# A change to a kernel

A Trainium2 kernel in raw Bass. Each change is traced through the code before it is run; then its result is given, and at the end why.

## The inputs

From the reference program:

~~~python
D_MODEL = 1024
BATCH = 1
SEQ = 256
DEPTH = 1
DEC_BATCH = 1
DEC_SEQ = 1024
PAST_LEN = 128
GRID_W = 64
RW_HEAD = 64
RW_HEADS = D_MODEL // RW_HEAD
RW_WIDTH = RW_HEADS * RW_HEAD
W_RANK = 64
A_RANK = 64
G_RANK = 128
DECAY_SCALE = math.exp(-0.5)
GN_EPS = 64e-5
ATT_HEAD = 128
ATT_Q_HEADS = D_MODEL // ATT_HEAD
ATT_KV_HEADS = 2
ATT_GROUP = ATT_Q_HEADS // ATT_KV_HEADS
ATT_Q = ATT_Q_HEADS * ATT_HEAD
ATT_KV = ATT_KV_HEADS * ATT_HEAD
Q_BLOCK = 128
ROPE_THETA = 10000.0
RMS_EPS = 1e-6
N_BRANCH = 2
D_FF = 4 * D_MODEL
LN_EPS = 1e-5
ALPHA = (2 * DEPTH) ** 0.25
BETA = (8 * DEPTH) ** -0.25
RW_SPLIT = [RW_WIDTH, RW_WIDTH, RW_WIDTH, 2 * W_RANK, 2 * A_RANK, G_RANK]
RW_COLS = sum(RW_SPLIT)
IN_SPLIT = [RW_COLS, ATT_Q, ATT_KV, ATT_KV, N_BRANCH * D_MODEL]
IN_COLS = sum(IN_SPLIT)
kernel_name = 'hybrid_rwkv7_axial_gqa_encoder'
_drawn_inputs = setup_inputs
def setup_inputs(seed: int = 0) -> dict:
    key = jax.random.key(seed)
    ks = iter(jax.random.split(key, 40))
    f32 = jnp.float32
    def nrm(shape, scale):
        return jax.random.normal(next(ks), shape, f32) * scale
    def unif(shape, lo, hi):
        return jax.random.uniform(next(ks), shape, f32, lo, hi)
    L, C, D = DEPTH, RW_WIDTH, D_MODEL
    return {
        'x_prompt': nrm((BATCH, SEQ, D), 1.0),
        'x_sample': nrm((DEC_BATCH, DEC_SEQ, D), 1.0),
        'w_in': nrm((L, D, IN_COLS), D ** -0.5),
        'rw_mu_prev': unif((L, RW_COLS), 0.0, 0.5),
        'rw_mu_next': unif((L, RW_COLS), 0.0, 0.5),
        'rw_w0': nrm((L, 2, C), 0.5) - 1.0,
        'rw_w_up': nrm((L, 2, W_RANK, C), 0.5 * W_RANK ** -0.5),
        'rw_a0': nrm((L, 2, C), 0.5),
        'rw_a_up': nrm((L, 2, A_RANK, C), 0.5 * A_RANK ** -0.5),
        'rw_g_up': nrm((L, G_RANK, C), G_RANK ** -0.5),
        'rw_k_k': 0.85 + nrm((L, C), 0.1),
        'rw_k_a': 1.0 + nrm((L, C), 0.1),
        'rw_r_k': nrm((L, C), 0.1),
        'rw_gn_g': 1.0 + nrm((L, C), 0.1),
        'rw_gn_b': nrm((L, C), 0.01),
        'q_norm': 1.0 + nrm((L, ATT_HEAD), 0.1),
        'k_norm': 1.0 + nrm((L, ATT_HEAD), 0.1),
        'w_proj_rwkv': nrm((L, C, D), BETA * C ** -0.5),
        'w_proj_attn': nrm((L, ATT_Q, D), BETA * ATT_Q ** -0.5),
        'w_out': nrm((L, D, D), BETA * D ** -0.5),
        'ln1_g': 1.0 + nrm((L, D), 0.1),
        'ln1_b': nrm((L, D), 0.01),
        'w_ff1': nrm((L, D, D_FF), BETA * D ** -0.5),
        'w_ff2': nrm((L, D_FF, D), BETA * D_FF ** -0.5),
        'ln2_g': 1.0 + nrm((L, D), 0.1),
        'ln2_b': nrm((L, D), 0.01),
    }
def setup_inputs(seed=0):
    import zlib
    import numpy as np
    out = dict(_drawn_inputs(seed))
    spreads = {}
    factors = {'rw_w0': 2.805,
     'rw_w_up': 8.0,
     'rw_a0': 2.978,
     'rw_a_up': 4.452,
     'rw_k_k': 22.137,
     'rw_k_a': 4.955,
     'rw_gn_g': 6.171,
     'rw_gn_b': 64.0,
     'q_norm': 8.0,
     'k_norm': 8.0,
     'w_proj_attn': 3.366,
     'ln1_b': 5.453,
     'ln2_b': 5.646}
    for name, (base, spread) in spreads.items():
        noise = np.random.default_rng([zlib.crc32(name.encode()), seed]).standard_normal(out[name].shape)
        drawn = base * np.exp(spread * noise) if base else spread * noise
        out[name] = __import__('jax').numpy.asarray(drawn.astype(out[name].dtype))
    for name, factor in factors.items():
        out[name] = (out[name] * factor).astype(out[name].dtype)
    return out
~~~

## The kernel

This version passes the check below. Parts that the changes do not touch are left out, as marked.

~~~python
import math
from contextlib import ExitStack
import concourse.bass as bass
from concourse import mybir
F32 = mybir.dt.float32
ALU = mybir.AluOpType
ACT = mybir.ActivationFunctionType
AX = mybir.AxisListType
D = 1024
KT = D // 128
SEQ_S, SEQ_P = 1024, 256
T = SEQ_S + SEQ_P
SPANS = [(0, 512), (512, 512), (1024, 256)]
PAIRS = 8
CH = 64
# ... lines 16 to 20 left out
QH, KVH, HD = 8, 2, 128
ATT_SCALE = HD ** -0.5
FFN = 8
B_R, B_K, B_V, B_LOW, B_Q, B_AK, B_AV, B_GATE = 0, 8, 16, 24, 27, 35, 37, 39
# ... lines 25 to 31 left out
NCONST = C_CEN + 64
(P_MP, P_MN, P_W0, P_A0, P_KK, P_KA, P_RK, P_GG, P_GB) = (0, 3, 6, 8, 10, 11, 12, 13, 14)
P_OM, P_OKA = 15, 18
NPAIR = 15
G_MP, G_MN, G_QK, G_L1G, G_L1B, G_L2G, G_L2B = 0, 3, 6, 16, 24, 32, 40
NGLOB = 48
G_OM = 48
def dense_block(pe, ps, bank, w, act):
    for j, (t0, n) in enumerate(SPANS):
        for k in range(KT):
            last = pe.matmul(ps[:, bank + j, 0:n], w[:, 128 * k:128 * k + 128], act[:, k, t0:t0 + n],
                             start=(k == 0), stop=(k == KT - 1))
    return last
# ... lines 45 to 50 left out
    for j, (t0, n) in enumerate(SPANS):
        last = pe.matmul(ps[:, bank + j, 0:n], lhsT, src[:, t0:t0 + n], start=True, stop=True)
    return last
class Chain:
    def __init__(self, eng, sem, base=0):
        self.eng, self.sem, self.base, self.n = eng, sem, base, 0
    def __call__(self, ins):
        self.n += 1
        ins.then_inc(self.sem, 1)
    def sync(self):
        self.eng.wait_ge(self.sem, self.base + self.n)
    def then(self, ins):
        self(ins)
        self.sync()
class Stage:
    def __init__(self, nc, tag):
        self.nc, self.tag, self.ctx, self.used = nc, tag, ExitStack(), []
    def __enter__(self):
        self.ctx.__enter__()
        return self
    def __exit__(self, *a):
        self.ctx.__exit__(*a)
        self.nc.clear_and_free_semaphores(self.used)
        self.nc.all_engine_barrier()
    def sb(self, name, *shape):
        return self.ctx.enter_context(self.nc.sbuf_tensor(f"{self.tag}_{name}", list(shape), F32))
    def psum(self):
        return self.ctx.enter_context(self.nc.psum_tensor(f"{self.tag}_ps", [128, 8, 512], F32))
    def sem(self, name):
        self.used.append(self.nc.alloc_semaphore(f"{self.tag}_{name}"))
        return self.used[-1]
    def sems(self, names):
        return [self.sem(n) for n in names.split()]
    def block(self):
        return self.ctx.enter_context(self.nc.Block())
def set_of(ps, bank):
    return ps[:, bank:bank + 3, :].rearrange("p b n -> p (b n)")[:, 0:T]
def load_stage(nc, hbm, xT, cst, glob):
    with Stage(nc, "ld") as st:
        loaded, = st.sems("loaded")
        om, = st.sems("om")
        block = st.block()
        @block.sync
        def _(sp):
            sp.dma_start(cst[:, :], hbm["consts"]).then_inc(loaded, 16)
            sp.dma_start(glob[:, 0:NGLOB], hbm["glob"]).then_inc(loaded, 16)
            sp.dma_start(xT[:, :, :], hbm["xT"].rearrange("(k p) t -> p k t", p=128)).then_inc(loaded, 16)
            sp.wait_ge(loaded, 48)
        @block.vector
        def _(dve):
            ch = Chain(dve, om)
            dve.wait_ge(loaded, 48)
            ch.then(dve.tensor_tensor(glob[:, G_OM:G_OM + 3], glob[:, G_MP:G_MP + 3], glob[:, G_MN:G_MN + 3], ALU.add))
            ch.then(dve.tensor_scalar(glob[:, G_OM:G_OM + 3], glob[:, G_OM:G_OM + 3], -1.0, 1.0, ALU.mult, ALU.add))
def attention_heads(nc, hbm, xT, cst, glob, qs, qp, ks, kp, vt):
    with Stage(nc, "qk") as st:
# ... lines 107 to 110 left out
        ps = st.psum()
        w_ready = st.sems("w_ready0 w_ready1")
        tab_ready, wv_ready = st.sems("tab_ready wv_ready")
        z_ready, sq_ready, zq_done, stat_ready, rt_ready, zn_ready, rot_ready, xc_ready = st.sems(
# ... lines 115 to 118 left out
        block = st.block()
        @block.sync
        def _(sp):
            for sem in (rot_used, rope_done):
                sp.sem_inc(sem, 1)
            def load(s, head):
                sp.dma_start(w[s][:, :], hbm["w_in"][B_Q + head:B_Q + head + 1, :, :].rearrange("a p n -> (a p) n")
                             if isinstance(head, int) else
                             hbm["w_in"][bass.ds(head + B_Q, 1), :, :].rearrange("a p n -> (a p) n")).then_inc(w_ready[s], 16)
            load(0, 0)
            load(1, 1)
            sp.dma_start(cos[:, :], hbm["cos"]).then_inc(tab_ready, 16)
            sp.dma_start(sin[:, :], hbm["sin"]).then_inc(tab_ready, 16)
            sp.dma_start(wv[:, :, :], hbm["w_in"][B_AV:B_AV + 2, :, :].rearrange("a p n -> p a n")).then_inc(wv_ready, 16)
            with sp.Fori(1, nh // 2, 1) as i:
                for s in range(2):
                    sp.wait_ge(z_ready, i * 2 + (s - 1))
                    load(s, i * 2 + s)
            sp.wait_ge(tab_ready, 32)
# ... lines 138 to 160 left out
        def _(act):
            with act.Fori(0, nh // 2, 1) as i:
                for s in range(2):
                    act.wait_ge(z_ready, i * 2 + s + 1)
                    act.activation(sq[s][:, :], set_of(ps, 3 * s), ACT.Square).then_inc(sq_ready, 1)
                for s in range(2):
                    act.wait_ge(stat_ready, i * 2 + s + 1)
                    act.activation(rt[s][:, :], set_of(ps, 3 * s), ACT.Ln, bias=cst[:, C_EPS:C_EPS + 1],
                                   scale=D / HD).then_inc(ln_done, 1)
                    act.wait_ge(ln_done, i * 2 + s + 1)
                    settle(act, passed)
                    act.activation(rt[s][:, :], rt[s][:, :], ACT.Exp, scale=-0.5).then_inc(rt_ready, 1)
            for t in range(T // 128):
                act.wait_ge(v_ready, t + 1)
                act.activation(vt[:, t, :], ps[:, 6 + t % 2, 0:256], ACT.Copy).then_inc(v_used, 1)
        @block.gpsimd
        def _(pool):
            pool.wait_ge(tab_ready, 32)
            with pool.Fori(0, nh // 2, 1) as i:
                for s in range(2):
                    pool.wait_ge(zn_ready, i * 2 + s + 1)
                    pool.wait_ge(rope_done, i * 4 + 1)
                    pool.tensor_tensor(xc[s][:, :], zq[s][:, :], cos[:, :], ALU.mult).then_inc(xc_ready, 1)
        @block.vector
        def _(dve):
            def heads(i, out_s, out_p, h0):
# ... lines 187 to 194 left out
                for s in range(2):
                    dve.wait_ge(rot_ready, n + s + 1)
                    dve.wait_ge(tab_ready, 32)
                    dve.tensor_tensor(tmp[s][:, :], set_of(ps, 3 * s), sin[:, :], ALU.mult).then_inc(rot_used, 1)
# ... lines 199 to 208 left out
def attention_core(nc, hbm, cst, qs, qp, ks, kp, vt):
    with Stage(nc, "at") as st:
# ... lines 211 to 213 left out
        mx, nm, rs, ri = (st.sb(n, 128, 2) for n in ("mx", "nm", "rs", "ri"))
        ps = st.psum()
        (q_staged, s_ready, nm_ready, exp_done, p_ready, t_ready, pT_dve, pT_act, o_ready, o_done, out_done,
         chain, ri_done) = st.sems("q_staged s_ready nm_ready exp_done p_ready t_ready pT_dve pT_act o_ready o_done out_done chain ri_done")
# ... lines 218 to 220 left out
        block = st.block()
# ... lines 222 to 231 left out
        def _(pool):
            pool.sem_inc(o_done, 2)
            pool.sem_inc(t_ready, 2)
            def stage(run, j, g, c):
                pool.wait_ge(s_ready, g + 1)
                pool.tensor_copy(qt[c][:, :], q_at(run, j)).then_inc(q_staged, 1)
            schedule(pool, stage)
        @block.tensor
        def _(pe):
# ... lines 241 to 257 left out
            def values(run, g, c):
                _, _, t0, kv, nk, _ = run
# ... lines 260 to 282 left out
        def _(act):
            act.sem_inc(exp_done, 1)
            def one(run, j, g, c):
                nk = run[4]
                act.wait_ge(nm_ready, g + 1)
                act.wait_ge(t_ready, g + 1)
                act.activation(p[c][:, 0:nk], ps[:, 2 * c:2 * c + 2, :].rearrange("p b n -> p (b n)")[:, 0:nk], ACT.Exp,
                               bias=nm[:, c:c + 1], scale=ATT_SCALE, accum_out=rs[:, c:c + 1]).then_inc(exp_done, 1)
                act.wait_ge(t_ready, g + 3)
                act.wait_ge(o_ready, g + 1)
                act.activation(pT[c][:, SEQ_S // 2:SEQ_S // 2 + nk // 2], ps[:, 5, 0:nk // 2], ACT.Copy).then_inc(pT_act, 1)
            schedule(act, one)
        @block.vector
        def _(dve):
            def probabilities(run, g, c):
                nk = run[4]
                dve.wait_ge(s_ready, g + 2)
                dve.reduce_max(mx[:, c:c + 1], ps[:, 2 * c:2 * c + 2, :].rearrange("p b n -> p (b n)")[:, 0:nk],
                               AX.X).then_inc(chain, 1)
                dve.wait_ge(chain, g + 1)
                dve.tensor_scalar(nm[:, c:c + 1], mx[:, c:c + 1], -ATT_SCALE, None, ALU.mult).then_inc(nm_ready, 1)
                dve.wait_ge(exp_done, g + 2)
                dve.reciprocal(ri[:, c:c + 1], rs[:, c:c + 1]).then_inc(ri_done, 1)
# ... lines 306 to 330 left out
        def _(sp):
            for sem in (s_ready, pT_dve, pT_act, o_ready):
                sp.sem_inc(sem, 1)
            tiles = sum(r[5] for r in runs)
            sp.wait_ge(o_done, tiles + 2)
            sp.dma_start(hbm["o_att"][:, :, 0:SEQ_S], qs[:, :].rearrange("p (h t) -> p h t", t=SEQ_S)).then_inc(out_done, 16)
            sp.dma_start(hbm["o_att"][:, :, SEQ_S:T], qp[:, :].rearrange("p (h t) -> p h t", t=SEQ_P)).then_inc(out_done, 16)
            sp.wait_ge(out_done, 32)
def shift_mix(dve, ch, out, src, mp, mn):
# ... lines 340 to 385 stand in the diff
        lw = [st.sb(f"lw{i}", 128, 256) for i in range(2)]
        pcs = st.sb("pcs", 128, PAIRS, NPAIR + 5)
        resets = st.sb("resets", 128, GT)
        k, r, v, kh, rs, tq, bon = (st.sb(n, 128, T) for n in ("k", "r", "v", "kh", "rs", "tq", "bon"))
        kt = [st.sb(f"kt{d}", 128, T) for d in range(2)]
        a = [[st.sb(f"a{i}{d}", 128, T) for d in range(2)] for i in range(2)]
        cw = [st.sb(f"cw{d}", 128, T) for d in range(2)]
# ... lines 393 to 395 left out
        ldst = st.sb("ldst", 128, T)
        ps = st.psum()
        KH, R = 2 * CH, 3 * CH
        bones = cst[:, C_BONES:C_BONES + 128]
        w_ready, lw_ready = st.sems("wk_ready wr_ready wv_ready"), st.sems("lw_ready0 lw_ready1")
        pc_ready, om_ready, set_up, pc_chain = st.sems("pc_ready om_ready set_up pc_chain")
        z_s, z_p = st.sems("k_s r_s v_s"), st.sems("k_p r_p v_p")
        own = st.sems("own_k own_r own_v")
        mix_s, mix_p = st.sems("mix_ks mix_rs mix_vs"), st.sems("mix_kp mix_rp mix_vp")
        low_ready, low_done, free6, free7 = st.sems("low_ready low_done free6 free7")
# ... lines 406 to 411 stand in the diff
        def used(bank, p, what):
            names = USES[bank]
            n = p * len(names) + names.index(what)
            return n if bank == 7 or (p == 0 and what in names[:4]) else n - 1
        def seg(x, j):
            t0, n = SPANS[j]
            return x[:, t0:t0 + n]
# ... lines 419 to 426 left out
        block = st.block()
        @block.sync
        def _(sp):
            blocks = (B_K, B_R, B_V)
            def weights(c, p):
                sp.dma_start(w[c][:, :], hbm["w_in"][blocks[c] + p]).then_inc(w_ready[c], 16)
            def low_weights(p):
                sp.dma_start(lw[p % 2][:, :], hbm["w_low"][p][:, 0:256]).then_inc(lw_ready[p % 2], 16)
            def send_half(p, d, hf):
# ... lines 436 to 448 stand in the diff
                    send_half(p - 1, 1, 0)
                    send_half(p - 1, 1, 1)
                if 0 < p < PAIRS - 1:
                    sp.wait_ge(low_ready, 6 * p)
                    low_weights(p + 1)
                if p < PAIRS - 1:
                    sp.wait_ge(z_p[0], p + 1)
                    weights(0, p + 1)
                if p:
                    sp.wait_ge(l0_copied, p)
                    sp.wait_ge(l1_copied, p)
                    sp.dma_start(hbm["ld"][p - 1], ldst[:, :]).then_inc(ld_sent, 16)
                    sp.wait_ge(bonus_done, p)
                    sp.dma_start(hbm["bon"][p - 1], bon[:, :]).then_inc(bon_sent, 16)
                if p < PAIRS - 1:
                    for c in (1, 2):
                        sp.wait_ge(z_p[c], p + 1)
                        weights(c, p + 1)
                if p < PAIRS:
                    sp.wait_ge(mix_s[2], p + 1)
# ... lines 469 to 474 stand in the diff
            for i in range(3):
# ... lines 476 to 481 stand in the diff
                    last = pe.matmul(ps[:, bank + j, 0:n], w[c][:, 128 * i:128 * i + 128], xT[:, i, t0:t0 + n],
                                     start=(i == 0), stop=(i == KT - 1))
                if j:
                    last.then_inc((z_s, z_p)[j - 1][c], 1)
            def low_piece(p, which, j):
# ... lines 487 to 492 stand in the diff
                last.then_inc(low_ready, 1)
            def lower(p, d, bank):
                for c in range(NCH):
                    n = slot_of(p, d, c // HC)
                    if c % HC == 0:
                        pe.wait_ge(ub_done, 6 * n + 6)
                    for h in range(2):
                        for half in range(2):
                            ak = ub[n % 3][64 * h:64 * h + 64, c % HC, CH * h + 32 * half:CH * h + 32 * half + 32]
                            kh_ = ub[n % 3][64 * h:64 * h + 64, c % HC, KH + 32 * half:KH + 32 * half + 32]
                            lhsT, rhs = (ak, kh_) if d == 0 else (kh_, ak)
                            at = 64 * h + 32 * half
                            last = pe.matmul(ps[at:at + 32, bank + c // 16, 32 * (c % 16):32 * (c % 16) + 32], lhsT, rhs,
                                             start=True, stop=True)
                    if c % HC == HC - 1:
                        last.then_inc(l_done, 1)
            def square_sums(p, bank, j):
# ... lines 510 to 517 stand in the diff
                low_piece(p, 0, 0)
                span(0, 0, 1)
                low_piece(p, 0, 1)
                if p:
                    pe.wait_ge(bonus_done, p)
                    lower(p - 1, 0, 3)
# ... lines 524 to 530 stand in the diff
                    pe.wait_ge(free6, used(6, p, "L"))
                    pe.wait_ge(free7, used(7, p, "a0"))
                    lower(p - 1, 1, 6)
# ... lines 534 to 537 left out
                pe.wait_ge(w_ready[2], 16 * p + 16)
                pe.wait_ge(mix_s[0], p + 1)
# ... lines 540 to 545 left out
                pe.wait_ge(mix_p[0], p + 1)
                span(2, 0, 2)
                square_sums(p, 6, 2)
                pe.wait_ge(mix_s[1], p + 1)
# ... lines 550 to 559 stand in the diff
            def sigmoids(p, which, j):
                n = SPANS[j][1]
                act.wait_ge(low_ready, 6 * p + 3 * which + j + 1)
                for d in range(2):
                    b = (P_W0, P_A0)[which] + d
                    act.activation(seg((cw, a[p % 2])[which][d], j), ps[:, 6 + d, 0:n], ACT.Sigmoid,
                                   bias=pcs[:, p, b:b + 1]).then_inc((free6, free7)[d], 1)
            def scale_own(p, c, x, part):
                s = pcs[:, p, P_OM + (1, 0, 2)[c]:P_OM + (1, 0, 2)[c] + 1]
                bank = (0, 3, 0)[c]
                act.wait_ge((z_s, z_p)[part][c], p + 1)
                if part == 0:
                    act.activation(x[:, 0:SEQ_S], ps[:, bank:bank + 2, :].rearrange("p b n -> p (b n)"), ACT.Copy,
                                   scale=s).then_inc(own[c], 1)
                else:
                    act.activation(x[:, SEQ_S:T], ps[:, bank + 2, 0:SEQ_P], ACT.Copy, scale=s).then_inc(own[c], 1)
            def logs(p, bank, j):
                act.wait_ge(ss_ready, 3 * p + j + 1)
                act.activation(seg(rs, j), ps[:, bank, 0:SPANS[j][1]], ACT.Ln).then_inc((free6, free7)[bank - 6], 1)
            def lower_out(p, d):
# ... lines 580 to 591 stand in the diff
                after(act, e_done, 4 * p)
                sigmoids(p, 0, 0)
                after(act, kh_done, p)
                scale_own(p, 0, k, 0)
                sigmoids(p, 0, 1)
                if p:
                    lower_out(p - 1, 0)
                scale_own(p, 0, k, 1)
                sigmoids(p, 0, 2)
                if p:
                    lower_out(p - 1, 1)
                act.wait_ge(mix_s[0], p + 1)
                act.wait_ge(mix_p[0], p + 1)
                act.activation(tq[:, :], k[:, :], ACT.Square, scale=pcs[:, p, P_KK:P_KK + 1]).then_inc(sq_done, 1)
# ... lines 606 to 612 left out
                after(act, bonus_done, p)
# ... lines 614 to 618 left out
                act.wait_ge(free6, used(6, p + 1, "w0"))
                act.wait_ge(free7, used(7, p + 1, "w0"))
                act.activation(rs[:, :], rs[:, :], ACT.Exp, scale=-0.5).then_inc(rs_done, 1)
                act.wait_ge(scan_done, 10 * p + 10)
                for d in range(2):
# ... lines 624 to 631 stand in the diff
                pool.memset(x[:, :, 0:1], 1.0).then_inc(set_up, 1)
            pool.memset(resets[:, :], 1.0).then_inc(pc_chain, 1)
            pool.wait_ge(pc_chain, 1)
            pool.memset(resets[:, :].rearrange("p (c n) -> p c n", n=CH)[:, :, 0:1], 0.0).then_inc(set_up, 1)
        @block.vector
        def _(dve):
            ch = Chain(dve, chain)
            dve.wait_ge(pc_ready, 16)
            om = pcs[:, :, P_OM:P_OM + 3]
            ch.then(dve.tensor_tensor(om, pcs[:, :, P_MP:P_MP + 3], pcs[:, :, P_MN:P_MN + 3], ALU.add))
            ch(dve.tensor_scalar(om, om, -1.0, 1.0, ALU.mult, ALU.add))
# ... lines 643 to 648 stand in the diff
                spans = ((0, SEQ_S, ps[:, bank:bank + 2, :].rearrange("p b n -> p (b n)")), (SEQ_S, T, ps[:, bank + 2, 0:SEQ_P]))
                for part in parts:
                    at, end, z = spans[part]
                    n = end - at
                    dve.wait_ge(own[c], 2 * p + part + 1)
                    ch(dve.scalar_tensor_tensor(x[:, at + 1:end], z[:, 0:n - 1], mp, x[:, at + 1:end], ALU.mult, ALU.add))
                ch.sync()
                for part in parts:
                    at, end, z = spans[part]
                    n = end - at
                    dve.scalar_tensor_tensor(x[:, at:end - 1], z[:, 1:n], mn, x[:, at:end - 1], ALU.mult, ALU.add).then_inc(
                        (mix_s, mix_p)[part][c], 1)
            def mixed(p, c):
                dve.wait_ge(mix_s[c], p + 1)
                dve.wait_ge(mix_p[c], p + 1)
# ... lines 664 to 687 left out
            for p in range(PAIRS):
# ... lines 689 to 693 left out
                dve.wait_ge(free6, used(6, p, "w2") + 1)
                dve.wait_ge(free7, used(7, p, "w2") + 1)
# ... lines 696 to 718 left out
                ch.then(dve.tensor_scalar(rs[:, :], rs[:, :], 1e12, pcs[:, p, P_KK:P_KK + 1], ALU.min, ALU.mult))
                dve.tensor_tensor(kh[:, :], rs[:, :], k[:, :], ALU.mult).then_inc(kh_done, 1)
                mixed(p, 2)
                dve.wait_ge(bonus_ready, p + 1)
                dve.tensor_tensor(bon[:, :], set_of(ps, 3), v[:, :], ALU.mult).then_inc(bonus_done, 1)
                dve.wait_ge(kh_done, p + 1)
            products(PAIRS - 1, 0)
            products(PAIRS - 1, 1)
# ... lines 727 to 733 stand in the diff
        ld = [st.sb(f"ld{i}", 128, 120, 32) for i in range(2)]
        inv = [st.sb(f"inv{i}", 128, 32, 4, 32) for i in range(2)]
        flip = st.sb("flip", 128, 32, 4, 32)
        tmp = st.sb("tmp", 128, 4 * 240)
        back = [st.sb(f"back{i}", 128, 120, 32) for i in range(2)]
        ps = st.psum()
        w_ready, ld_ready = st.sems("w0 w1 w2"), st.sems("ld_ready0 ld_ready1")
# ... lines 741 to 753 stand in the diff
        def nth(piece):
            return ORDER.index(piece)
        def rows_of(b):
            return 40 * BATCH[b][1]
        block = st.block()
        @block.sync
        def _(sp):
            def lower(b):
                p0, n = BATCH[b]
                sp.dma_start(ld[b % 2][:, 0:40 * n, :].rearrange("p (q u) n -> p q (u n)", q=n),
                             hbm["ld"][p0:p0 + n].rearrange("q p n -> p q n")).then_inc(ld_ready[b % 2], 16)
            def inverses(b, i):
                p0, n = BATCH[b]
                for d in range(2):
                    dst = hbm["nb"] if i == d else hbm["rb"]
                    sp.dma_start(dst[p0:p0 + n, d].rearrange("q p n -> p q n"),
# ... lines 770 to 781 stand in the diff
                for bat in range(3):
                    for i in range(2):
                        at = nth((bat, "back", 8 * i + 7))
                        if [s for s in SLOTS if (bat, "back", 8 * i + 7) in SLOTS[s]][0] // 3 + 1 == b:
# ... lines 786 to 795 stand in the diff
                n, bank = rows_of(b), 6 + at % 2
                if at >= 2:
                    pe.wait_ge(t_copied, at - 1)
# ... lines 799 to 803 left out
                else:
                    if g % 8 == 0:
                        pe.wait_ge((inverted, flipped)[g // 8], b + 1)
                    for i in range(4):
                        src = (inv[b % 2], flip)[g // 8][0:n, 4 * (g % 8) + i].rearrange("p q c -> p (q c)")
# ... lines 809 to 815 stand in the diff
                for j, (t0, n) in enumerate(SPANS):
                    for i in range(KT):
                        last = pe.matmul(ps[:, 3 * (b % 2) + j, 0:n], w[b % 3][:, 128 * i:128 * i + 128], xT[:, i, t0:t0 + n],
                                         start=(i == 0), stop=(i == KT - 1))
                    if j == 2:
                        last.then_inc(z_ready, 1)
                    for what in SLOTS.get(3 * b + j, ()):
                        piece(at, *what)
                        at += 1
        @block.scalar
        def _(act):
            def piece(at, b, kind, g):
                n, bank = rows_of(b), 6 + at % 2
                act.wait_ge(t_ready, at + 1)
                if kind == "fwd":
                    if b == 2 and g == 0:
                        act.wait_ge(t_copied, nth((0, "back", 15)) + 1)
                    act.activation(inv[b % 2][0:n, 4 * g:4 * g + 4].rearrange("p r q c -> p (r q c)"), ps[0:n, bank, :],
                                   ACT.Copy).then_inc(t_copied, 1)
                else:
# ... lines 836 to 838 left out
                    act.activation(back[g // 8][:, 0:n, x:x + 4].rearrange("p u r -> p r u"),
                                   ps[:, bank, :].rearrange("p (r u) -> p r u", r=4)[:, :, 0:n], ACT.Copy).then_inc(t_copied, 1)
                    if g == 1:
# ... lines 842 to 854 stand in the diff
        @block.vector
        def _(dve):
            ch = Chain(dve, chain)
            def mask(b):
                n = rows_of(b)
                dve.wait_ge(ld_ready[b % 2], 16 * (b // 2) + 16)
                dve.tensor_tensor(ld[b % 2][:, 0:n, :], ld[b % 2][:, 0:n, :],
# ... lines 862 to 867 stand in the diff
                dve.wait_ge(t_copied, nth((b, "fwd", 7)) + 1)
                for q in range(4):
                    ch(dve.memset(x[0:n].rearrange("p r q c -> p (r q c)")[:, 32 * q:4096:129], 1.0))
                ch.sync()
                for s in range(1, 31):
                    m = 31 - s
                    t = tmp[0:n, 0:4 * m * s].rearrange("p (r q c) -> p r q c", q=4, r=m)
                    ch.then(dve.tensor_tensor(t, x[0:n, s + 1:32, :, s:s + 1].broadcast_to([n, m, 4, s]),
# ... lines 876 to 883 left out
def state_stage(nc, hbm, cst, pv, oR):
    with Stage(nc, "rc") as st:
# ... lines 886 to 896 left out
        ps = st.psum()
# ... lines 898 to 900 left out
        ub_ready = st.sems("ub_ready0 ub_ready1 ub_ready2")
        nb_ready = st.sems("nb_ready0 nb_ready1 nb_ready2")
        set_up, sc_ready, masked, kt_done, v_ready, v_done, x_ready, w_done, n_ready, nf_done = st.sems(
            "set_up sc_ready masked kt_done v_ready v_done x_ready w_done n_ready nf_done")
        bd_ready, b_ready, b_done, u_ready, u_done, s_ready, t_done, s_done, o_ready, o_done = st.sems(
# ... lines 906 to 918 left out
        block = st.block()
# ... lines 920 to 1035 left out
        def _(act):
            def transposes(g, q):
                n = 4 * g + q
                act.wait_ge(masked, n + 1)
                act.activation(KTt[g % 2][:, 2 * q:2 * q + 2, :, :], score_view(ps, q, 128, CH), ACT.Copy).then_inc(kt_done, 1)
            def evict(g):
                for h in range(2):
                    rows = slice(64 * h, 64 * h + 64)
                    act.activation(X[g % 2][rows, :, 1 - h, :], ps[rows, UB, :].rearrange("p (u n) -> p u n", n=CH),
                                   ACT.Copy).then_inc(v_done, 1)
# ... lines 1046 to 1050 left out
            for g in range(NSTEP):
                act.wait_ge(x_ready, g + 1)
                act.activation(Wt[:, :, :], ps[:, CB, 0:256].rearrange("p (u n) -> p u n", n=32), ACT.Copy, scale=-1.0).then_inc(w_done, 1)
# ... lines 1054 to 1069 left out
        def _(pool):
            for i in range(3):
                pool.tensor_copy(ub[i][:, :, 5 * CH:6 * CH], ident64.unsqueeze(1).broadcast_to([128, U, CH])).then_inc(set_up, 1)
        @block.vector
        def _(dve):
# ... lines 1075 to 1110 left out
            def outputs(g):
                q, i = 4 * (g // NCH), g % NCH
                dve.wait_ge(o_ready, g + 1)
                for d in range(2):
                    c = chunk(g, d)
                    dst = oR[:, q:q + 4, CH * c:CH * c + CH]
# ... lines 1117 to 1142 left out
def merge_stage(nc, hbm, cst, oR, merged):
    with Stage(nc, "mg") as st:
        w = [st.sb(f"w{j}", 128, D) for j in range(2)]
        oA = st.sb("oA", 128, KT, T)
        gate = [st.sb(f"gate{j}", 128, T) for j in range(2)]
        gd, wg, pcs = st.sb("gd", 128, T), st.sb("wg", 128, PAIRS, 128), st.sb("pcs", 128, PAIRS, NPAIR)
        bon = st.sb("bon", 128, T)
        sq, rt = st.sb("sq", 128, T), st.sb("rt", 128, T)
        ps = st.psum()
        bones = cst[:, C_BONES:C_BONES + 128]
        w_ready, gate_ready = (st.sems(f"{n}0 {n}1") for n in ("w_ready", "gate_ready"))
        in_ready, low_ready, bon_ready = st.sems("in_ready low_ready bon_ready")
        z_ready, gated, added, sq_done, var_ready, ln_done, rt_done, g_ready, scaled, biased, normed = st.sems(
# ... lines 1156 to 1158 left out
        block = st.block()
        @block.sync
        def _(sp):
            def weights(i):
                sp.dma_start(w[i % 2][:, :], hbm["w_merge"][order(i)]).then_inc(w_ready[i % 2], 16)
            def gates(i):
# ... lines 1165 to 1187 left out
        def _(pe):
            def piece(bank, lhsT, src, j, done):
                t0, n = SPANS[j]
# ... lines 1191 to 1216 left out
        def _(act):
            for i in range(KT):
                if i:
                    act.wait_ge(var_ready, 3 * i)
                act.activation(sq[:, :], oR[:, i, :], ACT.Square).then_inc(sq_done, 1)
                for j, (t0, n) in enumerate(SPANS):
                    act.wait_ge(var_ready, 3 * i + j + 1)
                    if i and j == 0:
                        act.wait_ge(scaled, 3 * i)
                    act.activation(rt[:, t0:t0 + n], ps[:, 6, 0:n], ACT.Ln, bias=cst[:, C_EPS + 1:C_EPS + 2],
                                   scale=1.0 / CH).then_inc(ln_done, 1)
                    act.wait_ge(ln_done, 3 * i + j + 1)
                    act.activation(rt[:, t0:t0 + n], rt[:, t0:t0 + n], ACT.Exp, scale=-0.5).then_inc(rt_done, 1)
# ... lines 1230 to 1256 left out
def tail_stage(nc, hbm, cst, glob, xT, merged, acc):
    with Stage(nc, "tl") as st:
# ... lines 1259 to 1264 left out
        ps = st.psum()
        w_ready = st.sems("w_ready0 w_ready1 w_ready2")
# ... lines 1267 to 1355 left out
        block = st.block()
# ... lines 1357 to 1455 left out
        def _(act):
# ... lines 1457 to 1479 left out
            def affine(q, k):
                g, b = (G_L1G, G_L1B) if q < N2H0 else (G_L2G, G_L2B)
                act.wait_ge(scaled, 8 * q + k + 1)
                act.activation(rows(q, k), rows(q, k), ACT.Identity, bias=glob[:, b + k:b + k + 1],
                               scale=glob[:, g + k:g + k + 1]).then_inc(normed, 1)
# ... lines 1485 to 1512 left out
        def _(dve):
            def add_weights(n, which):
                a = lambda i, j: weights_of(n, i, j)
                if which == 1:
                    dve.wait_ge(w_ready[n % 3], 16 * (n // 3) + 16)
# ... lines 1518 to 1546 left out
            def gather(n, i, j, b, ready, done, first, before=None):
# ... lines 1548 to 1552 left out
                if first and (what == "out" or g % FFN == 0):
                    at = H * half_of(n) + Q * j
                    dve.scalar_tensor_tensor(y, xT[:, p + 4 * i, at:at + Q], ALPHA, bank(n, b), ALU.mult, ALU.add).then_inc(done, 1)
# ... lines 1556 to 1582 left out
            def scale(q, k):
# ... lines 1584 to 1650 left out
def encoder_layer(nc, hbm):
# ... lines 1652 to 1654 left out
        hbm[name] = nc.dram_tensor(name, shape, F32).ap()
    with ExitStack() as ctx:
        def sb(name, *shape):
            return ctx.enter_context(nc.sbuf_tensor(name, list(shape), F32))
        xT = sb("xT", 128, KT, T)
        cst = sb("cst", 128, NCONST)
        glob = sb("glob", 128, NGLOB + 3)
        load_stage(nc, hbm, xT, cst, glob)
        with ExitStack() as a:
# ... lines 1664 to 1667 left out
            vt = sa("vt", 128, T // 128, KVH * HD)
            attention_heads(nc, hbm, xT, cst, glob, qs, qp, ks, kp, vt)
            attention_core(nc, hbm, cst, qs, qp, ks, kp, vt)
        with ExitStack() as a:
# ... lines 1672 to 1680 stand in the diff
            merge_stage(nc, hbm, cst, oR, merged)
            tail_stage(nc, hbm, cst, glob, xT, merged, oR)
def constants():
# ... lines 1684 to 1696 left out
        at = C_MSK + 128 * d
# ... lines 1698 to 1717 left out
def lay_out(inp):
# ... lines 1719 to 1728 left out
    gates = a["w_in"][B_GATE:]
# ... lines 1730 to 1758 left out
    hbm = {name: nc.dram_tensor(f"in_{name}", a.shape, mybir.dt.from_np(a.dtype), kind="ExternalInput").ap()
           for name, a in arrays.items()}
# ... lines 1761 to 1765 left out
~~~

## The check

Each version is built for the chip and then run in the instruction-level simulator with its race detector on. The run must end, and the outputs must be finite and agree with the reference within bounds. A version can fail by a data race, a semaphore race, a deadlock, NaN or inf, wrong values, a read of memory that it has not written, or a refusal by the build. The simulator fills memory that was never written with NaN and refuses most reads of bytes that still belong to an earlier tile.

## Change 1, to the kernel above

~~~diff
--- before.py
+++ after.py
@@ -340,46 +340,7 @@
     for a, b in ((0, SEQ_S), (SEQ_S, T)):
         ch.then(dve.scalar_tensor_tensor(out[:, a + 1:b], src[:, a:b - 1], mp, out[:, a + 1:b], ALU.mult, ALU.add))
         ch.then(dve.scalar_tensor_tensor(out[:, a:b - 1], src[:, a + 1:b], mn, out[:, a:b - 1], ALU.mult, ALU.add))
-def low_rank_stage(nc, hbm, xT, glob, low):
-    with Stage(nc, "lr") as st:
-        w = [st.sb(f"w{i}", 128, D) for i in range(3)]
-        gd = st.sb("gd", 128, T)
-        ps = st.psum()
-        w_ready = st.sems("w0 w1 w2")
-        z_ready, om_done, mixed, chain, gd_sent = st.sems("z_ready om_done mixed chain gd_sent")
-        dst = (low[0], low[1], gd)
-        block = st.block()
-        @block.sync
-        def _(sp):
-            for c in range(3):
-                sp.dma_start(w[c][:, :], hbm["w_in"][B_LOW + c]).then_inc(w_ready[c], 16)
-            sp.wait_ge(om_done, 5)
-            sp.dma_start(hbm["gd"], gd[:, :]).then_inc(gd_sent, 16)
-            sp.wait_ge(gd_sent, 16)
-        @block.tensor
-        def _(pe):
-            for c in range(3):
-                pe.wait_ge(w_ready[c], 16)
-                if c == 2:
-                    pe.wait_ge(mixed, 1)
-                dense_block(pe, ps, 3 * (c % 2), w[c], xT).then_inc(z_ready, 1)
-        @block.scalar
-        def _(act):
-            for c in range(3):
-                act.wait_ge(z_ready, c + 1)
-                act.activation(dst[c][:, :], set_of(ps, 3 * (c % 2)), ACT.Copy, scale=glob[:, G_OM + c:G_OM + c + 1]).then_inc(om_done, 1)
-            act.wait_ge(mixed, 3)
-            act.activation(low[0][:, :], low[0][:, :], ACT.Tanh).then_inc(om_done, 1)
-            act.activation(gd[:, :], gd[:, :], ACT.Sigmoid).then_inc(om_done, 1)
-        @block.vector
-        def _(dve):
-            ch = Chain(dve, chain)
-            for c in range(3):
-                dve.wait_ge(om_done, c + 1)
-                shift_mix(dve, ch, dst[c], set_of(ps, 3 * (c % 2)), glob[:, G_MP + c:G_MP + c + 1],
-                          glob[:, G_MN + c:G_MN + c + 1])
-                dve.sem_inc(mixed, 1)
-def scaled_stage(nc, hbm, xT, cst, low, pv):
+def scaled_stage(nc, hbm, xT, cst, glob, low, pv):
     with Stage(nc, "ra") as st:
         HC = NCH // 2
         w = [st.sb(f"w{c}", 128, D) for c in range(3)]
@@ -406,6 +367,8 @@
         sq_done, ss_ready, ln_done, rs_done, scan_done, e_done = st.sems("sq_done ss_ready ln_done rs_done scan_done e_done")
         kh_done, bsum, bonus_ready, bonus_done, ub_done = st.sems("kh_done bsum bonus_ready bonus_done ub_done")
         l_done, l0_copied, chain = st.sems("l_done l0_copied chain")
+        lz_ready, l_own, l_mixed, l_tanh = st.sems("lz_ready l_own l_mixed l_tanh")
+        gate_ready, gate_done, gate_sent = st.sems("gate_ready gate_done gate_sent")
         ub_sent = st.sems("ub_sent0 ub_sent1 ub_sent2")
         v_sent, bon_sent, ld_sent, l1_copied = st.sems("v_sent bon_sent ld_sent l1_copied")
         USES = {6: ("w0", "w1", "w2", "L", "a0", "a1", "a2", "ss0", "ss2"), 7: ("w0", "w1", "w2", "a0", "a1", "a2", "ss1")}
@@ -436,13 +399,20 @@
                 n = slot_of(p, d, hf)
                 sp.wait_ge(ub_done, 6 * n + 6)
                 sp.dma_start(hbm["ub"][p, d][:, HC * hf:HC * hf + HC, CH:5 * CH], ub[n % 3][:, :, :]).then_inc(ub_sent[n % 3], 16)
+            for c in range(2):
+                sp.dma_start(w[c][:, :], hbm["w_in"][B_LOW + c]).then_inc(w_ready[c], 16)
             sp.dma_start(pcs[:, :, 0:NPAIR], hbm["pcols"]).then_inc(pc_ready, 16)
-            weights(0, 0)
             low_weights(0)
-            weights(1, 0)
             weights(2, 0)
             low_weights(1)
+            for c in range(2):
+                sp.wait_ge(lz_ready, c + 1)
+                weights(c, 0)
             for p in range(PAIRS + 1):
+                if p == PAIRS:
+                    for c in range(2):
+                        sp.wait_ge(z_p[c], PAIRS)
+                        sp.dma_start(w[c][:, :], hbm["w_gate"][c]).then_inc(w_ready[c], 16)
                 if p:
                     send_half(p - 1, 0, 0)
                     send_half(p - 1, 0, 1)
@@ -469,6 +439,10 @@
                     sp.wait_ge(mix_p[2], p + 1)
                     for d in range(2):
                         sp.dma_start(hbm["ub"][p, d][:, :, 0:CH], v[:, :].rearrange("p (c n) -> p c n", n=CH)).then_inc(v_sent, 16)
+            for c in range(2):
+                sp.wait_ge(gate_done, c + 1)
+                sp.dma_start(hbm["gates"][c], (tq, rs)[c][:, :]).then_inc(gate_sent, 16)
+            sp.wait_ge(gate_sent, 32)
             sp.wait_ge(v_sent, 32 * PAIRS)
             sp.wait_ge(bon_sent, 16 * PAIRS)
             sp.wait_ge(ld_sent, 16 * PAIRS)
@@ -476,6 +450,12 @@
                 sp.wait_ge(ub_sent[i], 16 * len(range(i, 4 * PAIRS, 3)))
         @block.tensor
         def _(pe):
+            def whole(c, bank):
+                for j, (t0, n) in enumerate(SPANS):
+                    for i in range(KT):
+                        last = pe.matmul(ps[:, bank + j, 0:n], w[c][:, 128 * i:128 * i + 128], xT[:, i, t0:t0 + n],
+                                         start=(i == 0), stop=(i == KT - 1))
+                return last
             def span(c, bank, j):
                 t0, n = SPANS[j]
                 for i in range(KT):
@@ -487,6 +467,8 @@
                 t0, n = SPANS[j]
                 after(pe, free6, used(6, p, "wa"[which] + str(j)))
                 after(pe, free7, used(7, p, "wa"[which] + str(j)))
+                if p == 0 and j == 0:
+                    pe.wait_ge((l_tanh, l_mixed)[which], 1 + which)
                 for d in range(2):
                     last = pe.matmul(ps[:, 6 + d, 0:n], lw[p % 2][64 * d:64 * d + 64, 128 * which:128 * which + 128],
                                      low[which][64 * d:64 * d + 64, t0:t0 + n], start=True, stop=True)
@@ -510,8 +492,12 @@
                 t0, n = SPANS[j]
                 pe.wait_ge((free6, free7)[bank - 6], used(bank, p, f"ss{j}"))
                 pe.matmul(ps[:, bank, 0:n], bones, tq[:, t0:t0 + n], start=True, stop=True).then_inc(ss_ready, 1)
+            for c in range(2):
+                pe.wait_ge(w_ready[c], 16)
+                whole(c, 3 * c).then_inc(lz_ready, 1)
+            pe.wait_ge(l_mixed, 1)
             for p in range(PAIRS):
-                pe.wait_ge(w_ready[0], 16 * p + 16)
+                pe.wait_ge(w_ready[0], 16 * p + 32)
                 after(pe, mix_s[2], p)
                 span(0, 0, 0)
                 pe.wait_ge(lw_ready[p % 2], 16 * (p // 2) + 16)
@@ -524,7 +510,9 @@
                 after(pe, mix_p[2], p)
                 span(0, 0, 2)
                 low_piece(p, 0, 2)
-                pe.wait_ge(w_ready[1], 16 * p + 16)
+                pe.wait_ge(w_ready[1], 16 * p + 32)
+                if p == 0:
+                    pe.wait_ge(l_mixed, 2)
                 after(pe, l0_copied, p)
                 span(1, 3, 0)
                 if p:
@@ -550,10 +538,17 @@
                 pe.wait_ge(mix_p[1], p + 1)
                 pe.wait_ge(bsum, p + 1)
                 wide(pe, ps, 3, bones, bon).then_inc(bonus_ready, 1)
-            pe.wait_ge(bonus_done, PAIRS)
-            lower(PAIRS - 1, 0, 3)
+            pe.wait_ge(w_ready[0], 16 * PAIRS + 32)
+            pe.wait_ge(mix_s[2], PAIRS)
+            pe.wait_ge(mix_p[2], PAIRS)
+            whole(0, 0).then_inc(gate_ready, 1)
             pe.wait_ge(free6, used(6, PAIRS, "w0"))
             pe.wait_ge(free7, used(7, PAIRS, "w0"))
+            lower(PAIRS - 1, 0, 6)
+            pe.wait_ge(w_ready[1], 16 * PAIRS + 32)
+            pe.wait_ge(bonus_done, PAIRS)
+            whole(1, 3).then_inc(gate_ready, 1)
+            pe.wait_ge(l0_copied, PAIRS)
             lower(PAIRS - 1, 1, 6)
         @block.scalar
         def _(act):
@@ -580,12 +575,18 @@
                 act.wait_ge(l_done, 4 * p + 2 * d + 2)
                 if p and d == 0:
                     act.wait_ge(ld_sent, 16 * p)
-                bank = (3, 6)[d]
+                bank = 6 if d or p == PAIRS - 1 else 3
                 act.activation(ldst[:, 640 * d:640 * d + 640], ps[:, bank:bank + 2, :].rearrange("p b n -> p (b n)")[:, 0:640],
                                ACT.Copy, scale=-1.0).then_inc((l0_copied, l1_copied)[d], 1)
                 if d:
                     act.wait_ge(l1_copied, p + 1)
                     act.sem_inc(free6, 1)
+            for c in range(2):
+                act.wait_ge(lz_ready, c + 1)
+                act.activation(low[c][:, :], set_of(ps, 3 * c), ACT.Copy, scale=glob[:, G_OM + c:G_OM + c + 1]).then_inc(l_own, 1)
+                if c == 0:
+                    act.wait_ge(l_mixed, 1)
+                    act.activation(low[0][:, :], low[0][:, :], ACT.Tanh).then_inc(l_tanh, 1)
             act.wait_ge(om_ready, 1)
             act.wait_ge(set_up, 5)
             for p in range(PAIRS):
@@ -624,8 +625,11 @@
                     src = cw[d][:, :].rearrange("p (c n) -> p c n", n=CH)
                     act.activation(Q[d][:, :, 1:CH + 1], src, ACT.Exp, scale=DECAY_SCALE).then_inc(e_done, 1)
                     act.activation(P[d][:, :, 1:CH + 1], src, ACT.Exp, scale=-DECAY_SCALE).then_inc(e_done, 1)
-            lower_out(PAIRS - 1, 0)
-            lower_out(PAIRS - 1, 1)
+            act.wait_ge(kh_done, PAIRS)
+            for c in range(2):
+                act.wait_ge(gate_ready, c + 1)
+                act.activation((tq, rs)[c][:, :], set_of(ps, 3 * c), ACT.Sigmoid).then_inc(gate_done, 1)
+                lower_out(PAIRS - 1, c)
         @block.gpsimd
         def _(pool):
             for x in (*P, *Q):
@@ -643,6 +647,10 @@
             ch.then(dve.tensor_scalar(pcs[:, :, P_OKA:P_OKA + 1], pcs[:, :, P_KA:P_KA + 1], -1.0, 1.0, ALU.mult, ALU.add))
             dve.sem_inc(om_ready, 1)
             dve.wait_ge(set_up, 5)
+            for c in range(2):
+                dve.wait_ge(l_own, c + 1)
+                shift_mix(dve, ch, low[c], set_of(ps, 3 * c), glob[:, G_MP + c:G_MP + c + 1], glob[:, G_MN + c:G_MN + c + 1])
+                dve.sem_inc(l_mixed, 1)
             def mix(p, c, x, parts):
                 bank, j = (0, 3, 0)[c], (1, 0, 2)[c]
                 mp, mn = (pcs[:, p, q + j:q + j + 1] for q in (P_MP, P_MN))
@@ -727,7 +735,7 @@
             ch.sync()
 def pv_at(d, p, c):
     return 160 * d + NCH * p + c
-def gate_stage(nc, hbm, xT, cst):
+def gate_stage(nc, hbm, xT, cst, glob):
     with Stage(nc, "rg") as st:
         w = [st.sb(f"w{i}", 128, D) for i in range(3)]
         gate = [st.sb(f"gate{i}", 128, T) for i in range(2)]
@@ -741,13 +749,17 @@
         z_ready, gate_done, masked, t_ready, t_copied, flipped, inverted, chain = st.sems(
             "z_ready gate_done masked t_ready t_copied flipped inverted chain")
         gate_sent, back_sent = st.sems("gate_sent0 gate_sent1"), st.sems("back_sent")[0]
+        l_own, l_mixed, l_chain = st.sems("l_own l_mixed l_chain")
         ident = cst[:, C_ID:C_ID + 128]
+        NB = 2 * KT - 1
+        def source(b):
+            return hbm["w_in"][B_LOW + 2] if b == 0 else hbm["w_gate"][b + 1]
         BATCH = ((0, 3), (3, 3), (6, 2))
         SLOTS = {}
-        for b, first, n in ((0, 0, 4), (1, 4, 4), (2, 23, 2)):
+        for b, first, n in ((0, 0, 4), (1, 4, 4), (2, 22, 2)):
             for i in range(n):
                 SLOTS.setdefault(first + i, []).extend((b, "fwd", g) for g in range(8 // n * i, 8 // n * i + 8 // n))
-        for b, first, n in ((0, 15, 8), (1, 26, 8), (2, 37, 8)):
+        for b, first, n in ((0, 14, 8), (1, 25, 8), (2, 35, 8)):
             for i in range(n):
                 SLOTS.setdefault(first + i, []).extend((b, "back", g) for g in range(2 * i, 2 * i + 2))
         ORDER = [piece for s in sorted(SLOTS) for piece in SLOTS[s]]
@@ -770,12 +782,12 @@
                                  back[i][:, 0:40 * n, :].rearrange("p (q e u) n -> p q e (u n)", q=n, e=2)[:, :, d]).then_inc(back_sent, 16)
             lower(0)
             for i in range(3):
-                sp.dma_start(w[i][:, :], hbm["w_gate"][i]).then_inc(w_ready[i], 16)
+                sp.dma_start(w[i][:, :], source(i)).then_inc(w_ready[i], 16)
             lower(1)
-            for b in range(2 * KT):
-                if b + 3 < 2 * KT:
+            for b in range(NB):
+                if b + 3 < NB:
                     sp.wait_ge(z_ready, b + 1)
-                    sp.dma_start(w[b % 3][:, :], hbm["w_gate"][b + 3]).then_inc(w_ready[b % 3], 16)
+                    sp.dma_start(w[b % 3][:, :], source(b + 3)).then_inc(w_ready[b % 3], 16)
                 if b == 4:
                     sp.wait_ge(t_copied, nth((0, "fwd", 7)) + 1)
                     lower(2)
@@ -786,10 +798,10 @@
                             sp.wait_ge(t_copied, at + 1)
                             inverses(bat, i)
                 sp.wait_ge(gate_done, b + 1)
-                sp.dma_start(hbm["gates"][b], gate[b % 2][:, :]).then_inc(gate_sent[b % 2], 16)
+                sp.dma_start(hbm["gates"][b + 1] if b else hbm["gd"], gate[b % 2][:, :]).then_inc(gate_sent[b % 2], 16)
             sp.wait_ge(back_sent, 16 * 12)
             for i in range(2):
-                sp.wait_ge(gate_sent[i], 16 * KT)
+                sp.wait_ge(gate_sent[i], 16 * len(range(i, NB, 2)))
         @block.tensor
         def _(pe):
             def piece(at, b, kind, g):
@@ -809,7 +821,7 @@
                         last = pe.transpose(ps[:, bank, 128 * i:128 * i + n], src, ident[0:n, 0:n])
                 last.then_inc(t_ready, 1)
             at = 0
-            for b in range(2 * KT):
+            for b in range(NB):
                 pe.wait_ge(w_ready[b % 3], 16 * (b // 3) + 16)
                 if b >= 2:
                     pe.wait_ge(gate_done, b - 1)
@@ -842,13 +854,18 @@
                         act.wait_ge(inverted, b + 1)
                         act.activation(flip[0:n], inv[b % 2][0:n].rearrange("p r q c -> p c q r"), ACT.Copy).then_inc(flipped, 1)
             at = 0
-            for b in range(2 * KT):
+            for b in range(NB):
                 for j in range(3):
                     if j == 2:
                         act.wait_ge(z_ready, b + 1)
                         if b >= 2:
                             act.wait_ge(gate_sent[b % 2], 16 * (b // 2))
-                        act.activation(gate[b % 2][:, :], set_of(ps, 3 * (b % 2)), ACT.Sigmoid).then_inc(gate_done, 1)
+                        if b:
+                            act.activation(gate[b % 2][:, :], set_of(ps, 3 * (b % 2)), ACT.Sigmoid).then_inc(gate_done, 1)
+                        else:
+                            act.activation(gate[0][:, :], set_of(ps, 0), ACT.Copy, scale=glob[:, G_OM + 2:G_OM + 3]).then_inc(l_own, 1)
+                            act.wait_ge(l_mixed, 1)
+                            act.activation(gate[0][:, :], gate[0][:, :], ACT.Sigmoid).then_inc(gate_done, 1)
                     for what in SLOTS.get(3 * b + j, ()):
                         piece(at, *what)
                         at += 1
@@ -862,6 +879,10 @@
                                   cst[:, C_STR:C_STR + 32].unsqueeze(1).broadcast_to([128, n, 32]), ALU.mult).then_inc(masked, 1)
             mask(0)
             mask(1)
+            lc = Chain(dve, l_chain)
+            dve.wait_ge(l_own, 1)
+            shift_mix(dve, lc, gate[0], set_of(ps, 0), glob[:, G_MP + 2:G_MP + 3], glob[:, G_MN + 2:G_MN + 3])
+            dve.sem_inc(l_mixed, 1)
             for b in range(3):
                 n, x = rows_of(b), inv[b % 2]
                 after(dve, inverted, b)
@@ -1672,9 +1693,8 @@
             pv = a.enter_context(nc.sbuf_tensor("pv", [128, 2 * PAIRS * NCH], F32))
             with ExitStack() as b:
                 low = [b.enter_context(nc.sbuf_tensor(f"low{i}", [128, T], F32)) for i in range(2)]
-                low_rank_stage(nc, hbm, xT, glob, low)
-                scaled_stage(nc, hbm, xT, cst, low, pv)
-            gate_stage(nc, hbm, xT, cst)
+                scaled_stage(nc, hbm, xT, cst, glob, low, pv)
+            gate_stage(nc, hbm, xT, cst, glob)
             oR = a.enter_context(nc.sbuf_tensor("oR", [128, KT, T], F32))
             state_stage(nc, hbm, cst, pv, oR)
             merged = a.enter_context(nc.sbuf_tensor("merged", [128, KT, T], F32))
~~~

### Trace

1. Hunks in order.
- `low_rank_stage` is removed. `scaled_stage` gains `glob`.
- New semaphores `lz_ready l_own l_mixed l_tanh gate_ready gate_done gate_sent`.
- SP first loads `B_LOW+c` into `w[0]`, `w[1]`, then the pair-0 weights. At p=PAIRS it loads `w_gate[0..1]`, and at the end it stores `tq`, `rs` to `gates`.
- PE: `whole` into banks 0-2 and 3-5 at both ends, `w_ready` thresholds +16, and the last `lower(…,0)` moved to bank 6.
- ACT: low copies, Tanh, gate sigmoids, and the bank choice in `lower_out`.
- DVE: two `shift_mix` calls in `scaled_stage`.
- `gate_stage`: `NB = 15`, `source(b)`, shifted `SLOTS`, block 0 producing `gd`, `l_own l_mixed l_chain`.
- Calls updated.

2. Weight counts in `scaled_stage`. `w_ready[0]` takes 16 for the low block, 8×16 for the pairs and 16 for the gate: 16, 32, ..., 144, 160. PE waits 16, then `16 * p + 32` (32 at p=0, 80 at p=3, 144 at p=7), then `16 * PAIRS + 32` = 160. Is `w[c]` overwritten while it is read? `weights(c, 0)` follows `lz_ready >= c + 1`, on the last matmul of `whole`. The gate load follows `z_p[c] >= PAIRS`, on the last span of pair 7. The Trainium skill's TensorE page has matmuls complete in program order, so both close.

3. Low blocks at the start. PE fills banks 0-2, ACT copies them to `low[0]` (`l_own` 1), DVE mixes from the same banks through `ch.then` and raises `l_mixed` to 1, and ACT applies Tanh (`l_tanh` 1). Could `span(0, 0, 0)` write bank 0 during the mix? `pe.wait_ge(l_mixed, 1)` stands before the loop. Bank 3 is guarded by `l_mixed >= 2` before `span(1, 3, 0)` at p=0. `low_piece` waits for `l_tanh >= 1` or `l_mixed >= 2` before its first read. ACT's second copy needs `lz_ready >= 2`, which PE raises without waiting on ACT. DVE needs `pc_ready` and `set_up`, neither of which depends on the low blocks. No cycle. `glob` column `G_OM` was written in the load stage, whose exit has a barrier.

4. End of `scaled_stage`, banks. `whole(0, 0)` follows `mix_s[2]` and `mix_p[2]` at 8, so the DVE reads of v are over. `lower(7, 0, 6)` follows `used(6, 8, "w0")` = 72-1 = 71. Pair 0 gives 8 releases (no "L") and seven pairs give 9: 71. For bank 7 it is 56 = 8×7. `lower_out(7, 0)` picks bank 6 by `d or p == PAIRS - 1`, and `lower(7, 1, 6)` waits for `l0_copied >= 8`. `whole(1, 3)` waits for `bonus_done >= 8`. Banks are ordered.

5. End of `scaled_stage`, buffers and progress. `rs` is last read by DVE for `kh`, closed by `act.wait_ge(kh_done, PAIRS)`. `tq` is read by `square_sums`, and `logs` waits for `ss_ready` first. Any use of `tq` or `rs` in the left-out DVE lines 664-687 cannot be checked. ACT takes `gate_ready` 1, then `l_done` 30, then `gate_ready` 2. PE produces them in that order, needing `ub_done` from `products(7, …)`, which waits on no gate in any printed line. SP issues the gate weights before `send_half(7, …)`, and their waits on `z_p` do not need those sends. `ld_sent >= 112` is met by the seven stores for pairs 0-6. SP's final `gate_sent` wait of 32 matches two stores. No hang here.

6. Gate indices in `gate_stage`. `source(0)` is `w_in[B_LOW + 2]`, and `source(1..14)` is `w_gate[2..15]`. The store goes to `gates[b + 1]` for b=1..14, or `gd` for b=0. With `gates[0..1]` from step 5, all sixteen are covered. Final `gate_sent` waits are 16×8 for even b and 16×7 for odd, equal to the stores. `w_ready[b % 3]` counts are 16 per load.

7. Block 0. ACT copies to `gate[0]` (`l_own`), DVE mixes after `mask(0)` and `mask(1)`, `l_mixed` becomes 1, then Sigmoid. Do the masks wait on something behind ACT? They need `ld_ready`, and both loads are issued before SP's loop. The mix stands before the inversions, and PE reuses banks 0-2 at b=2 only after `gate_done >= 1`. Closed.

8. Slots. Forward pieces sit at 0-3, 4-7 and 22-23. Back pieces sit at 14-21, 25-32 and 35-42. PE and ACT visit `3 * b + j` up to 3×14+2 = 44, so all pieces run. `(0, "back", 15)` at slot 21 precedes `(2, "fwd", 0)` at 22.

9. Does SP, which also has one block fewer, send every inverse? It calls `inverses(bat, i)` when the slot of `(bat, "back", 8 * i + 7)` satisfies `// 3 + 1 == b`. Piece 7 lies at first+3 and piece 15 at first+7.
- Batch 0: slots 17, 21 give b = 6, 8.
- Batch 1: slots 28, 32 give b = 10, 11.
- Batch 2: slots 38, 42 give b = 13 and 42//3+1 = 15.

SP runs `for b in range(NB)`, that is b = 0..14, so b = 15 never occurs. Before the change batch 2 had slots 40 and 44, giving 14 and 15, and `range(2 * KT)` reached 15. `inverses(2, 1)` is therefore never issued.

10. Consequence. Each call of `inverses` issues two DMAs (`for d in range(2)`), each `then_inc(back_sent, 16)`. Six calls would give 12 × 16 = 192. Five calls give 160. SP then meets `sp.wait_ge(back_sent, 16 * 12)`, which needs 192. The printed SP lines after the loop hold only this wait and the `gate_sent` waits, so nothing raises `back_sent` further. SP never leaves its block.

11. Could an earlier fault show first? The riskiest new accesses before this point are the reuse of banks 6/7 by the last `lower(…, 0)` and the writes over `tq` and `rs`. The first closes by `used` and `l0_copied`. The second closes for the printed readers by `ss_ready` and `kh_done`, with only unseen lines left. The missing send is fixed by arithmetic on every schedule: `back_sent` stops at 160 against a wait for 192. The forecast is a hang in `gate_stage`, before the missing inverse half can be read by a later stage.

Verdict before the run: it deadlocks (chance of passing: 3 in 100).

### Result

The version deadlocked.

~~~text
DeadlockException: Deadlock detected!
simulate(): machine quiescent with 5 timeline(s) still parked — deadlock:
  The program has branches, so an instruction said to be still to come may never run.
  Core 0: SP is stuck at I-5514 (EventSemaphore, just after kernel.py:801): rg_back_sent (Sem115) is 160 and must be >= 192. Everything found on this core that adds to it has run; SP I-5507 (DMACopy, kernel.py:781) is the last in program order.
  Core 0: PE is stuck at I-6876 (EventSemaphore, just after kernel.py:830): barrier_Pool_Activation_PE_DVE_SP_release (Sem97) is 0 and must be >= 1. PL I-6883 (EventSemaphore, just before kernel.py:73) would add 4, but comes 1 instruction after I-6882, where PL is stuck; 7 more instructions would add to it.
  Core 0: ACT is stuck at I-6874 (EventSemaphore, just after kernel.py:864): barrier_Pool_Activation_PE_DVE_SP_release (Sem97) is 0 and must be >= 1. PL I-6883 (EventSemaphore, just before kernel.py:73) would add 4, but comes 1 instruction after I-6882, where PL is stuck; 7 more instructions would add to it.
  Core 0: DVE is stuck at I-6878 (EventSemaphore, just after kernel.py:898): barrier_Pool_Activation_PE_DVE_SP_release (Sem97) is 0 and must be >= 1. PL I-6883 (EventSemaphore, just before kernel.py:73) would add 4, but comes 1 instruction after I-6882, where PL is stuck; 7 more instructions would add to it.
  ... the rest is left out
~~~

## Trying a fix

Steps 9 and 10 found this fault. SP's `rg_back_sent` stands at 160 against 192, and the 32 missing belong to `inverses(2, 1)`, due at b = 15. PE, ACT and DVE merely wait at the barrier. The last back piece must end by slot 41.

~~~diff
--- before.py
+++ after.py
@@ -760,5 +760,5 @@
             for i in range(n):
                 SLOTS.setdefault(first + i, []).extend((b, "fwd", g) for g in range(8 // n * i, 8 // n * i + 8 // n))
-        for b, first, n in ((0, 14, 8), (1, 25, 8), (2, 35, 8)):
+        for b, first, n in ((0, 14, 8), (1, 25, 8), (2, 34, 8)):
             for i in range(n):
                 SLOTS.setdefault(first + i, []).extend((b, "back", g) for g in range(2 * i, 2 * i + 2))
~~~

Batch 2 now occupies slots 34-41: its sends fall at b = 13 and 41 // 3 + 1 = 14, so six calls give 192. Piece order is unchanged, and batch 1 ends at slot 32. A left-out reuse wait on `back` could block at slot 34, but PE can still raise `z_ready` to 12, which releases `inverses(1, 1)`. The remaining risk is a race or wrong value that the hang hid, in block 0 or in a later stage. Chance of passing: 88 in 100.

The patched version passed the check.

The run confirms that all six `inverses` calls are made and that SP's wait for 192 is met; a chip was not run. The patch cures the fault and adds no wait. It gives up one slot between batch 2's forward and back pieces. "The last back piece must end by slot 41" is too strong: SP's send test could be mended instead. The forecast's reuse wait on `back` guesses at left-out lines.

## Why change 1 failed

The deciding rule is arithmetic in the code: a send tied to the test `// 3 + 1 == b` is issued only if the loop reaches that value, and the final wait counts the sends of every batch. A chip would hang too, because no remaining instruction raises the semaphore.

The trace in hindsight. The forecast was right. Step 9 decided it, and step 10 turned it into the count that the message shows.

The result confirms that the program passes the end of `scaled_stage` without a hang, as step 5 argued. The patched version changes none of those lines and passes, so the race doubt left open in step 5, on `tq` and `rs` in the left-out DVE lines, is settled for the simulator only.

To carry over. When work is sent from inside a loop by a computed trip number, and the loop's trips or that number change, evaluate the number for every item, the last above all. Compare the total of increments with the final wait.
